# Scheduling of the adaLN side jobs in the gate/up tile loop of `ffn`

A Trainium2 kernel in Tile, reviewed for correctness before it was run.

## The reference

~~~python
import jax, jax.numpy as jnp
from jax import lax
import numpy as np
D_MODEL = 1024
BATCH = 1
SEQ = 256
DEPTH = 1
ATTN_HEADS = 8
ATTN_WIDTH = D_MODEL // 2
ATTN_HEAD_DIM = ATTN_WIDTH // ATTN_HEADS
MLSTM_HEADS = 4
MLSTM_WIDTH = D_MODEL - ATTN_WIDTH
MLSTM_HEAD_DIM = MLSTM_WIDTH // MLSTM_HEADS
IN_COLS = 3 * ATTN_WIDTH + 2 * MLSTM_WIDTH
CONV_WIDTH = 4
MLSTM_CHUNK = 64
MOBA_BLOCK = 256
MOBA_TOPK = 3
MOBA_QCHUNK = 32
D_FF = ((8 * D_MODEL // 3 + 127) // 128) * 128
N_MOD = 9
EPS = 1e-6
kernel_name = 'hymba_moba_mlstm_macaron_adaln'
def rmsnorm(x, g):
    xf = x.astype(jnp.float32)
    y = xf * lax.rsqrt(jnp.mean(xf * xf, axis=-1, keepdims=True) + EPS)
    return (y * g.astype(jnp.float32)).astype(x.dtype)
def modulate(h, shift, scale):
    return h * (1 + scale) + shift
def swiglu(h, w_gate, w_up, w_down):
    return (jax.nn.silu(h @ w_gate) * (h @ w_up)) @ w_down
def causal_depthwise_conv(x, w, b):
    C = x.shape[-1]
    out = lax.conv_general_dilated(x, w[:, None, :], window_strides=(1,),
                                   padding=((CONV_WIDTH - 1, 0),),
                                   dimension_numbers=('NWC', 'WIO', 'NWC'),
                                   feature_group_count=C)
    return out + b
def moba_attention(q, k, v):
    B, H, S, d = q.shape
    s_pad = -(-S // MOBA_BLOCK) * MOBA_BLOCK
    pad = s_pad - S
    if pad:
        padw = ((0, 0), (0, 0), (0, pad), (0, 0))
        q, k, v = jnp.pad(q, padw), jnp.pad(k, padw), jnp.pad(v, padw)
    nb = s_pad // MOBA_BLOCK
    topk = min(MOBA_TOPK, nb)
    k_blocks = k.reshape(B, H, nb, MOBA_BLOCK, d)
    v_blocks = v.reshape(B, H, nb, MOBA_BLOCK, d)
    k_mean = jnp.mean(k_blocks.astype(jnp.float32), axis=3)
    gate = jnp.einsum('bhsd,bhnd->bhsn', q.astype(jnp.float32), k_mean)
    q_block = jnp.arange(s_pad) // MOBA_BLOCK
    fully_past = jnp.arange(nb)[None, :] < q_block[:, None]
    gate = jnp.where(fully_past, gate, -jnp.inf)
    top_val, top_idx = lax.top_k(gate, topk)
    sel_valid = jnp.isfinite(top_val)
    n_chunks = s_pad // MOBA_QCHUNK
    def to_chunks(a):
        return jnp.moveaxis(a.reshape(B, H, n_chunks, MOBA_QCHUNK, *a.shape[3:]), 2, 0)
    b_idx = jnp.arange(B)[:, None, None]
    h_idx = jnp.arange(H)[None, :, None]
    scale = d ** -0.5
    n_sel = topk * MOBA_BLOCK
    def attend_chunk(args):
        q_c, idx_c, valid_c, ci = args
        blk = ci * MOBA_QCHUNK // MOBA_BLOCK
        flat = idx_c.reshape(B, H, MOBA_QCHUNK * topk)
        k_sel = k_blocks[b_idx, h_idx, flat].reshape(B, H, MOBA_QCHUNK, n_sel, d)
        v_sel = v_blocks[b_idx, h_idx, flat].reshape(B, H, MOBA_QCHUNK, n_sel, d)
        s_sel = jnp.einsum('bhqd,bhqnd->bhqn', q_c, k_sel).astype(jnp.float32) * scale
        s_sel = jnp.where(jnp.repeat(valid_c, MOBA_BLOCK, axis=-1), s_sel, -jnp.inf)
        k_own = lax.dynamic_index_in_dim(k_blocks, blk, axis=2, keepdims=False)
        v_own = lax.dynamic_index_in_dim(v_blocks, blk, axis=2, keepdims=False)
        s_own = jnp.einsum('bhqd,bhkd->bhqk', q_c, k_own).astype(jnp.float32) * scale
        q_pos = ci * MOBA_QCHUNK + jnp.arange(MOBA_QCHUNK)
        k_pos = blk * MOBA_BLOCK + jnp.arange(MOBA_BLOCK)
        s_own = jnp.where(k_pos[None, :] <= q_pos[:, None], s_own, -jnp.inf)
        p = jax.nn.softmax(jnp.concatenate([s_sel, s_own], axis=-1), axis=-1).astype(v.dtype)
        return (jnp.einsum('bhqn,bhqnd->bhqd', p[..., :n_sel], v_sel)
                + jnp.einsum('bhqk,bhkd->bhqd', p[..., n_sel:], v_own))
    out = lax.map(attend_chunk, (to_chunks(q), to_chunks(top_idx), to_chunks(sel_valid),
                                 jnp.arange(n_chunks)))
    out = jnp.moveaxis(out, 0, 2).reshape(B, H, s_pad, d)
    return out[:, :, :S]
def mlstm_chunkwise(q, k, v, i_pre, log_f):
    B, H, S, d = q.shape
    L = MLSTM_CHUNK
    nc = S // L
    def chunks(a):
        return jnp.moveaxis(a.reshape(B, H, nc, L, *a.shape[3:]), 2, 0)
    qc, kc, vc, ic = chunks(q), chunks(k), chunks(v), chunks(i_pre)
    bc = jnp.cumsum(chunks(log_f), axis=-1)
    causal = jnp.tril(jnp.ones((L, L), dtype=bool))
    def step(carry, xs):
        C, n, m = carry
        q_, k_, v_, i_, b_ = xs
        log_d = jnp.where(causal, b_[..., :, None] - b_[..., None, :] + i_[..., None, :], -jnp.inf)
        log_inter = b_ + m[..., None]
        m_t = jnp.maximum(log_inter, jnp.max(log_d, axis=-1))
        w_intra = jnp.exp(log_d - m_t[..., None])
        w_inter = jnp.exp(log_inter - m_t)
        s = jnp.einsum('bhtd,bhsd->bhts', q_, k_) * w_intra
        num = (jnp.einsum('bhts,bhsv->bhtv', s, v_)
               + w_inter[..., None] * jnp.einsum('bhvk,bhtk->bhtv', C, q_))
        den = jnp.sum(s, axis=-1) + w_inter * jnp.einsum('bhk,bhtk->bht', n, q_)
        h = num / jnp.maximum(jnp.abs(den), jnp.exp(-m_t))[..., None]
        b_last = b_[..., -1]
        log_g = b_last[..., None] - b_ + i_
        m_new = jnp.maximum(b_last + m, jnp.max(log_g, axis=-1))
        w_g = jnp.exp(log_g - m_new[..., None])
        decay = jnp.exp(b_last + m - m_new)
        C = decay[..., None, None] * C + jnp.einsum('bhsv,bhsk->bhvk', v_ * w_g[..., None], k_)
        n = decay[..., None] * n + jnp.einsum('bhs,bhsk->bhk', w_g, k_)
        return (C, n, m_new), h
    init = (jnp.zeros((B, H, d, d), jnp.float32), jnp.zeros((B, H, d), jnp.float32),
            jnp.zeros((B, H), jnp.float32))
    _, h = lax.scan(step, init, (qc, kc, vc, ic, bc))
    return jnp.moveaxis(h, 0, 2).reshape(B, H, S, d)
def hybrid_mixer(h, w_in, conv_w, conv_b, w_q_m, w_k_m, w_v_m, w_if, b_if,
                 mlstm_norm, mlstm_skip, attn_norm, w_out):
    B, S, _ = h.shape
    proj = h @ w_in
    q_a, k_a, v_a, x_m, z = jnp.split(
        proj, [ATTN_WIDTH, 2 * ATTN_WIDTH, 3 * ATTN_WIDTH, 3 * ATTN_WIDTH + MLSTM_WIDTH], axis=-1)
    def heads_a(t):
        return t.reshape(B, S, ATTN_HEADS, ATTN_HEAD_DIM).transpose(0, 2, 1, 3)
    o_a = moba_attention(heads_a(q_a), heads_a(k_a), heads_a(v_a))
    o_a = rmsnorm(o_a.transpose(0, 2, 1, 3).reshape(B, S, ATTN_WIDTH), attn_norm)
    x_conv = jax.nn.silu(causal_depthwise_conv(x_m, conv_w, conv_b))
    def headwise(t, w):
        return jnp.einsum('bshd,hde->bshe', t.reshape(B, S, MLSTM_HEADS, MLSTM_HEAD_DIM), w)
    q_m = headwise(x_conv, w_q_m)
    k_m = headwise(x_conv, w_k_m)
    v_m = headwise(x_m, w_v_m)
    gates = (jnp.concatenate([q_m, k_m, v_m], axis=-1).reshape(B, S, 3 * MLSTM_WIDTH) @ w_if
             + b_if).astype(jnp.float32)
    i_pre = gates[..., :MLSTM_HEADS].transpose(0, 2, 1)
    log_f = jax.nn.log_sigmoid(gates[..., MLSTM_HEADS:]).transpose(0, 2, 1)
    to_h = lambda t: t.transpose(0, 2, 1, 3).astype(jnp.float32)
    h_m = mlstm_chunkwise(to_h(q_m), to_h(k_m) * MLSTM_HEAD_DIM ** -0.5, to_h(v_m), i_pre, log_f)
    h_m = h_m.transpose(0, 2, 1, 3)
    mu = jnp.mean(h_m, axis=-1, keepdims=True)
    var = jnp.mean(jnp.square(h_m - mu), axis=-1, keepdims=True)
    h_m = ((h_m - mu) * lax.rsqrt(var + EPS)).reshape(B, S, MLSTM_WIDTH)
    h_m = h_m * mlstm_norm.astype(jnp.float32)
    o_m = (h_m.astype(h.dtype) + mlstm_skip * x_conv) * jax.nn.silu(z)
    return jnp.concatenate([o_a, o_m], axis=-1) @ w_out
def setup_inputs(seed: int = 0) -> dict:
    key = jax.random.key(seed)
    ks = jax.random.split(key, 32)
    L, D, F = DEPTH, D_MODEL, D_FF
    H, W, dh = MLSTM_HEADS, MLSTM_WIDTH, MLSTM_HEAD_DIM
    def nrm(k, shape, scale):
        return jax.random.normal(k, shape, jnp.float32) * scale
    b_if = jnp.concatenate([nrm(ks[15], (L, H), 0.1),
                            jnp.broadcast_to(jnp.linspace(3.0, 6.0, H, dtype=jnp.float32), (L, H))
                            + nrm(ks[16], (L, H), 0.1)], axis=-1)
    return {
        'x': nrm(ks[0], (BATCH, SEQ, D), 1.0),
        'c': nrm(ks[1], (BATCH, D), 1.0),
        'w_ada': nrm(ks[2], (L, D, N_MOD * D), 0.2 * D ** -0.5),
        'b_ada': nrm(ks[3], (L, N_MOD * D), 0.02),
        'ffn1_norm': 1.0 + nrm(ks[4], (L, D), 0.02),
        'ffn1_w_gate': nrm(ks[5], (L, D, F), D ** -0.5),
        'ffn1_w_up': nrm(ks[6], (L, D, F), D ** -0.5),
        'ffn1_w_down': nrm(ks[7], (L, F, D), F ** -0.5),
        'mix_norm': 1.0 + nrm(ks[8], (L, D), 0.02),
        'w_in': nrm(ks[9], (L, D, IN_COLS), D ** -0.5),
        'conv_w': nrm(ks[10], (L, CONV_WIDTH, W), CONV_WIDTH ** -0.5),
        'conv_b': nrm(ks[11], (L, W), 0.02),
        'w_q_m': nrm(ks[12], (L, H, dh, dh), dh ** -0.5),
        'w_k_m': nrm(ks[13], (L, H, dh, dh), dh ** -0.5),
        'w_v_m': nrm(ks[14], (L, H, dh, dh), dh ** -0.5),
        'w_if': nrm(ks[17], (L, 3 * W, 2 * H), 0.1 * (3 * W) ** -0.5),
        'b_if': b_if,
        'mlstm_norm': 1.0 + nrm(ks[18], (L, W), 0.02),
        'mlstm_skip': 1.0 + nrm(ks[19], (L, W), 0.02),
        'attn_norm': 1.0 + nrm(ks[20], (L, ATTN_WIDTH), 0.02),
        'w_out': nrm(ks[21], (L, D, D), D ** -0.5),
        'ffn2_norm': 1.0 + nrm(ks[22], (L, D), 0.02),
        'ffn2_w_gate': nrm(ks[23], (L, D, F), D ** -0.5),
        'ffn2_w_up': nrm(ks[24], (L, D, F), D ** -0.5),
        'ffn2_w_down': nrm(ks[25], (L, F, D), F ** -0.5),
        'final_norm': 1.0 + nrm(ks[26], (D,), 0.02),
    }
def reference(x, c, w_ada, b_ada, ffn1_norm, ffn1_w_gate, ffn1_w_up, ffn1_w_down,
              mix_norm, w_in, conv_w, conv_b, w_q_m, w_k_m, w_v_m, w_if, b_if,
              mlstm_norm, mlstm_skip, attn_norm, w_out,
              ffn2_norm, ffn2_w_gate, ffn2_w_up, ffn2_w_down, final_norm):
    B = x.shape[0]
    for l in range(DEPTH):
        mod = (c @ w_ada[l] + b_ada[l]).reshape(B, N_MOD, D_MODEL)
        sh1, sc1, g1, sh2, sc2, g2, sh3, sc3, g3 = [mod[:, None, i] for i in range(N_MOD)]
        h = modulate(rmsnorm(x, ffn1_norm[l]), sh1, sc1)
        x = x + 0.5 * (1 + g1) * swiglu(h, ffn1_w_gate[l], ffn1_w_up[l], ffn1_w_down[l])
        h = modulate(rmsnorm(x, mix_norm[l]), sh2, sc2)
        x = x + (1 + g2) * hybrid_mixer(h, w_in[l], conv_w[l], conv_b[l], w_q_m[l], w_k_m[l],
                                        w_v_m[l], w_if[l], b_if[l], mlstm_norm[l], mlstm_skip[l],
                                        attn_norm[l], w_out[l])
        h = modulate(rmsnorm(x, ffn2_norm[l]), sh3, sc3)
        x = x + 0.5 * (1 + g3) * swiglu(h, ffn2_w_gate[l], ffn2_w_up[l], ffn2_w_down[l])
    return rmsnorm(x, final_norm)
_first_inputs = setup_inputs
def setup_inputs(seed=0):
    import zlib
    import numpy as np
    out = dict(_first_inputs(seed))
    spreads = {}
    factors = {'ffn1_norm': 5.329,
     'mix_norm': 3.33,
     'conv_b': 4.685,
     'w_if': 2.945,
     'mlstm_norm': 56.2,
     'mlstm_skip': 23.765,
     'attn_norm': 46.352,
     'ffn2_norm': 28.831,
     'final_norm': 7.863}
    for name, (base, spread) in spreads.items():
        noise = np.random.default_rng([zlib.crc32(name.encode()), seed]).standard_normal(out[name].shape)
        drawn = base * np.exp(spread * noise) if base else spread * noise
        out[name] = __import__('jax').numpy.asarray(drawn.astype(out[name].dtype))
    for name, factor in factors.items():
        out[name] = (out[name] * factor).astype(out[name].dtype)
    return out
_narrow_inputs = setup_inputs
def setup_inputs(seed=0):
    out = dict(_narrow_inputs(seed))
    wider = {'mlstm_norm': 3.69, 'mlstm_skip': 3.53, 'attn_norm': 10.08, 'final_norm': 3.12}
    for name, times in wider.items():
        mean = out[name].mean()
        out[name] = (mean + times * (out[name] - mean)).astype(out[name].dtype)
    return out
_drawn_inputs = setup_inputs
def setup_inputs(seed=0):
    import zlib
    import numpy as np
    out = dict(_drawn_inputs(seed))
    spreads = {}
    factors = {}
    for name, (base, spread) in spreads.items():
        noise = np.random.default_rng([zlib.crc32(name.encode()), seed]).standard_normal(out[name].shape)
        drawn = base * np.exp(spread * noise) if base else spread * noise
        out[name] = __import__('jax').numpy.asarray(drawn.astype(out[name].dtype))
    for name, factor in factors.items():
        out[name] = (out[name] * factor).astype(out[name].dtype)
    return out
~~~

## The kernel before

This version read memory that it had not written, or went out of bounds:

~~~text
RuntimeError: Attempt to read data for sbuf tensor sh1_137 (id: 26) accessed memory that's uninitialized
~~~

~~~python
from contextlib import ExitStack
import numpy as np
import concourse.bass as bass
import concourse.tile as tile
from concourse import mybir
from concourse._compat import with_exitstack
from concourse.masks import make_identity
F32 = mybir.dt.float32
F32R = mybir.dt.float32r
BF16 = mybir.dt.bfloat16
AF = mybir.ActivationFunctionType
ALU = mybir.AluOpType
AX = mybir.AxisListType
P = 128
T = 256
D = 1024
ND = 8
NF = 22
NFA = (8, 0, 3)
W = T + 2
NH = 4
AH = 8
EPS = 1e-6
NEG = -1e30
C_BADA = 0
C_N1 = 72
C_N2 = 80
C_N3 = 88
C_NF = 96
C_CW = 104
C_CB = 120
C_MN = 124
C_SK = 128
C_AN = 132
C_BIF = 136
NSM = 137
@with_exitstack
def layer(ctx: ExitStack, tc: tile.TileContext, i, out: bass.AP):
    nc = tc.nc
    act, dve, pool, pe, sp = nc.scalar, nc.vector, nc.gpsimd, nc.tensor, nc.sync
    cst = ctx.enter_context(tc.tile_pool(name="cst", bufs=1))
    wp = ctx.enter_context(tc.tile_pool(name="wp", bufs=1))
    tmp = ctx.enter_context(tc.tile_pool(name="tmp", bufs=3))
    psp = ctx.enter_context(tc.tile_pool(name="psp", bufs=1, space=bass.MemoryType.PSUM))
    cnt = [0]
    def nm(s):
        cnt[0] += 1
        return f"{s}_{cnt[0]}"
    BANKS = {"b": 2, "m": 3, "a": 3}
    def bank(tag):
        return psp.tile([P, 512], F32, tag=tag, name=nm("ps" + tag), bufs=BANKS[tag])
    def t256(tag="t", dt=F32, bufs=2):
        return tmp.tile([P, T], dt, tag=tag, name=nm(tag), bufs=bufs)
    def as32(ap):
        return ap.bitcast(F32)
    def const(shape, dt, name):
        return cst.tile(shape, dt, tag=name, name=name)
    def dma(out, in_):
        return tc.keep_in_program_order(sp.dma_start(out, in_))
    def tables(name):
        tc.keep_in_program_order(act.preload_act_table_set(name))
    c_row = wp.tile([1, D], F32, tag="ada", name="c_row", bufs=3)
    x_sb = const([P, ND, T], F32, "x")
    sm = const([P, NSM], F32, "sm")
    dma(c_row, i["c"])
    dma(x_sb[:, 0:4], i["x"][:, 0:4])
    dma(x_sb[:, 4:8], i["x"][:, 4:8])
    dma(sm, i["small"])
    eps_t = const([P, 1], F32, "eps")
    dve.memset(eps_t, EPS)
    tables("natural_log_exp_and_others")
    ones_m = const([P, P], F32, "ones_m")
    dve.memset(ones_m, 1.0 / D)
    ones_1 = const([1, P], F32, "ones_1")
    dve.memset(ones_1, 1.0)
    ident = const([P, P], F32, "ident")
    make_identity(nc, ident)
    pw = bank("a")
    for _ in range(5):
        pe.matmul(pw[:, 0:P], ident, ident, start=True, stop=True)
    c_bc = const([P, D], F32, "c_bc")
    for k in range(2):
        pc = bank("m")
        pe.matmul(pc, ones_1, c_row[:, k * 512:(k + 1) * 512], start=True, stop=True)
        act.activation(c_bc[:, k * 512:(k + 1) * 512], pc, AF.Copy)
    ident_b = const([P, P], BF16, "ident_b")
    make_identity(nc, ident_b)
    maskq = const([P, P], BF16, "maskq")
    pool.memset(maskq, 0.0)
    pool.affine_select(out=maskq, in_=maskq, compare_op=ALU.is_ge, fill=NEG, base=0,
                       pattern=[[-1, P]], channel_multiplier=1)
    maskt = const([P, T], F32, "maskt")
    pool.memset(maskt, 0.0)
    pool.affine_select(out=maskt, in_=maskt, compare_op=ALU.is_ge, fill=NEG, base=0,
                       pattern=[[1, T]], channel_multiplier=-1)
    ohc = const([P, NH, NH], F32, "ohc")
    pool.memset(ohc, 0.0)
    for h in range(NH):
        pool.memset(ohc[:, h, h:h + 1], 1.0)
    oh32 = const([36, NH, P], F32, "oh32")
    pool.memset(oh32, 0.0)
    for base in (0, 32):
        pool.affine_select(out=oh32, in_=oh32, compare_op=ALU.not_equal, fill=1.0, base=base,
                           pattern=[[1, NH], [0, P]], channel_multiplier=-1)
    ohr = const([36, NH, P], F32R, "ohr")
    dve.tensor_copy(ohr, oh32)
    SP = 1024
    def load(src, cuts=1):
        n = src.shape[-1]
        raw = wp.tile([P, 2048], F32, tag="raw", name=nm("raw"), bufs=4)
        for k in range(cuts):
            dma(raw[:, k * n // cuts:(k + 1) * n // cuts], src[:, k * n // cuts:(k + 1) * n // cuts])
        return raw[:, 0:n]
    def split(raw):
        parts = []
        n = raw.shape[-1]
        for b in range(0, n, SP):
            m = min(SP, n - b)
            hi = wp.tile([P, SP], F32R, tag="whi", name=nm("whi"), bufs=5)
            lo = wp.tile([P, SP], F32R, tag="wlo", name=nm("wlo"), bufs=5)
            src = raw[:, b:b + m]
            act.activation(hi[:, 0:m], src, AF.Copy)
            dve.tensor_tensor(lo[:, 0:m], src, as32(hi[:, 0:m]), ALU.subtract)
            parts.append((hi, lo))
        return parts
    def part(w, b0, n):
        hi, lo = w[b0 // SP]
        b0 %= SP
        return hi[:, b0:b0 + n], lo[:, b0:b0 + n]
    def mm3(ps, w, b0, xh, xl, start, stop):
        hi, lo = part(w, b0, P)
        pe.matmul(ps, hi, xh, start=start, stop=False, skip_group_check=True)
        pe.matmul(ps, lo, xh, start=False, stop=False, skip_group_check=True)
        pe.matmul(ps, hi, xl, start=False, stop=stop, skip_group_check=True)
    mod = const([P, 72], F32, "mod")
    b1 = const([P, 72], F32, "b1")
    dve.tensor_scalar(b1, sm[:, 0:72], 1.0, None, ALU.add)
    gs = [const([P, ND], F32, f"gs{k}") for k in range(3)]
    sh = [const([P, ND], F32, f"sh{k}") for k in range(3)]
    gt = [const([P, ND], F32, f"gt{k}") for k in range(3)]
    NCOL = [C_N1, C_N2, C_N3]
    def ada(col, on_pool=False):
        t = wp.tile([P, D], F32, tag="ada", name=nm("ada"), bufs=3)
        dma(t, i["ada"][col])
        if on_pool:
            pr = wp.tile([P, D], F32, tag="prod", name=nm("prod"), bufs=1)
            pool.tensor_tensor(pr, t, c_bc, ALU.mult)
            junk = wp.tile([P, D], BF16, tag="junk2", name=nm("junk"), bufs=1)
            act.activation(junk, pr, AF.Copy, accum_out=mod[:, col:col + 1])
        else:
            junk = wp.tile([P, D], BF16, tag="junk", name=nm("junk"), bufs=1)
            dve.scalar_tensor_tensor(junk, t, 1.0, c_bc, ALU.mult, ALU.mult,
                                     accum_out=mod[:, col:col + 1])
    def ada_norm_fin(k, a, b):
        s0 = 24 * k
        dve.tensor_tensor(sh[k][:, a:b], mod[:, s0 + a:s0 + b], sm[:, s0 + a:s0 + b], ALU.add)
        t = tmp.tile([P, ND], F32, tag="fin", name=nm("fin"), bufs=2)
        dve.tensor_tensor(t[:, a:b], mod[:, s0 + 8 + a:s0 + 8 + b], b1[:, s0 + 8 + a:s0 + 8 + b], ALU.add)
        dve.tensor_tensor(gs[k][:, a:b], t[:, a:b], sm[:, NCOL[k] + a:NCOL[k] + b], ALU.mult)
    def ada_gate_fin(k):
        s0 = 24 * k + 16
        dve.tensor_tensor(gt[k], mod[:, s0:s0 + 8], b1[:, s0:s0 + 8], ALU.add)
        if k != 1:
            dve.tensor_scalar(gt[k], gt[k], 0.5, None, ALU.mult)
    def norm_jobs(k, on_pool=False):
        r = [lambda c=c: ada(24 * k + c, on_pool or c % 2) for c in range(16)]
        return r + [lambda: ada_norm_fin(k, 0, 8)]
    def gate_jobs(k, on_pool=False):
        r = [lambda c=c: ada(24 * k + 16 + c, on_pool or c % 2) for c in range(8)]
        return r + [lambda: ada_gate_fin(k)]
    def newton(r0, v, shape, tag):
        q = tmp.tile(shape, F32, tag="nw" + tag, name=nm("nw"), bufs=1)
        dve.scalar_tensor_tensor(q, r0, -0.5, r0, ALU.mult, ALU.mult)
        dve.tensor_tensor(q, q, v, ALU.mult)
        dve.scalar_tensor_tensor(r0, q, 1.5, r0, ALU.add, ALU.mult)
    def rstd_of(parts, scale=1.0, tag="m", pre=True):
        ps = bank(tag)[:, 0:T]
        for n, s in enumerate(parts):
            pe.matmul(ps, ones_m, s, start=(n == 0), stop=(n == len(parts) - 1))
        v = t256("rv", bufs=1)
        dve.tensor_scalar(v, ps, scale, EPS, ALU.mult, ALU.add)
        r = t256("rr", bufs=2)
        l = t256("rl", bufs=1)
        if pre:
            tables("natural_log_exp_and_others")
        act.activation(l, ps, AF.Ln, bias=eps_t, scale=scale)
        act.activation(r, l, AF.Exp, scale=-0.5)
        newton(r, v, [P, T], "x")
        return r
    hh = const([P, ND, W], F32R, "hh")
    hl = const([P, ND, W], F32R, "hl")
    def norm_h(k, d, r):
        t = t256("ht")
        dve.scalar_tensor_tensor(t, x_sb[:, d], gs[k][:, d:d + 1], r, ALU.mult, ALU.mult)
        act.activation(hh[:, d, 0:T], t, AF.Identity, bias=sh[k][:, d:d + 1])
        dve.scalar_tensor_tensor(hl[:, d, 0:T], t, sh[k][:, d:d + 1], as32(hh[:, d, 0:T]), ALU.add, ALU.subtract)
    def pre_h(k, d):
        act.activation(hh[:, d, 0:T], x_sb[:, d], AF.Copy, scale=gs[k][:, d:d + 1])
        dve.scalar_tensor_tensor(hl[:, d, 0:T], x_sb[:, d], gs[k][:, d:d + 1], as32(hh[:, d, 0:T]),
                                 ALU.mult, ALU.subtract)
    def pre_shift(k):
        for c in range(2):
            act.activation(hh[:, :, T + c], sh[k], AF.Copy)
            dve.tensor_tensor(hl[:, :, T + c], sh[k], as32(hh[:, :, T + c]), ALU.subtract)
    def hilo(hi, lo, src):
        act.activation(hi, src, AF.Copy)
        dve.tensor_tensor(lo, src, as32(hi), ALU.subtract)
    acc = const([P, T], F32, "acc")
    def add_sq(d, eng):
        s = t256("sq", bufs=3)
        act.activation(s, x_sb[:, d], AF.Square)
        if d == 0:
            eng.tensor_copy(acc, s)
        elif d < ND - 1:
            eng.tensor_tensor(acc, acc, s, ALU.add)
        return s
    def residual(d, ps, g, k):
        dve.scalar_tensor_tensor(x_sb[:, d], ps, g[:, d:d + 1], x_sb[:, d], ALU.mult, ALU.add)
        if k is None:
            s = add_sq(d, pool)
            pool.tensor_scalar(fin_u[0][:, d], x_sb[:, d], sm[:, C_NF + d:C_NF + d + 1], None, ALU.mult)
            return s
        if d == ND - 1:
            s = add_sq(d, pool)
            pre_h(k, d)
        else:
            pre_h(k, d)
            s = add_sq(d, pool)
        return s
    fin_u = [None]
    def finish(gh, gl, ft, g, u):
        s = t256("sl")
        act.activation(s, g, AF.Silu)
        m = t256("gm")
        dve.tensor_tensor(m, s, u, ALU.mult)
        hilo(gh[:, ft], gl[:, ft], m)
    def finish_pre(gh, gl, ft, g, u, r):
        c = tmp.tile([P, 1], F32, tag="col", name=nm("col"), bufs=3)
        act.activation(c, g[:, T:T + 1], AF.Copy)
        t = t256("ht")
        dve.tensor_tensor(t, r, g[:, 0:T], ALU.mult)
        s = t256("sl")
        act.activation(s, t, AF.Silu, bias=c)
        t2 = t256("ht")
        dve.tensor_tensor(t2, r, u[:, 0:T], ALU.mult)
        m = t256("gm")
        dve.scalar_tensor_tensor(m, t2, u[:, T:T + 1], s, ALU.add, ALU.mult)
        hilo(gh[:, ft], gl[:, ft], m)
    ring = ["b", "m", "a", "b", "m", "a", "m", "a"]
    def ffn(k, src, side, nxt):
        guA, guB, dn = src
        nfa = NFA[k]
        with tc.tile_pool(name=f"g{k}", bufs=1) as gp:
            gh = gp.tile([P, NF, T], F32R, name=f"gh{k}")
            gl = gp.tile([P, NF, T], F32R, name=f"gl{k}")
            if k == 0:
                ps = [bank(t) for t in ring]
                r = r1
                for d in range(ND):
                    ada(d, d > 0)
                    ada(8 + d)
                    raw = load(guA[d], 2 if d == 0 else 1)
                    ada_norm_fin(0, d, d + 1)
                    norm_h(k, d, r)
                    w = split(raw)
                    for ft in range(nfa):
                        for g in range(2):
                            b0 = (ft * 2 + g) * P
                            mm3(ps[ft][:, g * T:(g + 1) * T], w, b0, hh[:, d, 0:T], hl[:, d, 0:T],
                                start=(d == 0 and g == 0), stop=(d == ND - 1))
                late = [lambda ft=ft: finish(gh, gl, ft, ps[ft][:, 0:T], ps[ft][:, T:2 * T]) for ft in range(nfa)]
            else:
                ps = [bank(t) for t in ("a", "a", "a", "m", "b", "b")]
                for d in range(ND):
                    if d % 2 == 0:
                        w = split(load(guA[d // 2]))
                    for n in range(6):
                        mm3(ps[n][:, 0:W], w, (d % 2 * 6 + n) * P, hh[:, d], hl[:, d],
                            start=(d == 0), stop=(d == ND - 1))
                r = rstd_of([acc, nxt_sq[0]])
                for d in range(ND):
                    norm_h(k, d, r)
                late = [lambda ft=ft: finish_pre(gh, gl, ft, ps[2 * ft], ps[2 * ft + 1], r) for ft in range(nfa)]
            for ft in range(nfa, NF):
                if late:
                    late.pop(0)()
                w = split(load(guB[ft - nfa]))
                if late:
                    late.pop(0)()
                else:
                    side()
                pb = bank(ring[ft % 8])
                for d in range(ND):
                    for g in range(2):
                        b0 = (d * 2 + g) * P
                        mm3(pb[:, g * T:(g + 1) * T], w, b0, hh[:, d, 0:T], hl[:, d, 0:T],
                            start=(d == 0 and g == 0), stop=(d == ND - 1))
                finish(gh, gl, ft, pb[:, 0:T], pb[:, T:2 * T])
            if nxt is not None:
                pre_shift(nxt)
            w = None
            for d in range(ND):
                pd = bank(ring[d % 8])
                for ft in range(NF):
                    b = d * NF + ft
                    if b % 16 == 0:
                        side()
                        w = split(load(dn[b // 16]))
                    mm3(pd[:, 0:T], w, (b % 16) * P, gh[:, ft], gl[:, ft],
                        start=(ft == 0), stop=(ft == NF - 1))
                nxt_sq[0] = residual(d, pd[:, 0:T], gt[k], nxt)
    nxt_sq = [None]
    def sider(jobs, n):
        def side():
            for _ in range(n):
                if jobs:
                    jobs.pop(0)()
        return side
    sqs = []
    for d in range(ND):
        s = t256("sq", bufs=3) if d % 2 else t256("gm")
        if d % 2:
            dve.tensor_tensor(s, x_sb[:, d], x_sb[:, d], ALU.mult)
        else:
            act.activation(s, x_sb[:, d], AF.Square)
        sqs.append(s)
    r1 = rstd_of(sqs, pre=False)
    jobs = gate_jobs(0) + norm_jobs(1) + gate_jobs(1)
    ffn(0, (i["guA1"], i["guB1"], i["dn1"]), sider(jobs, 2), 1)
    while jobs:
        jobs.pop(0)()
    with tc.tile_pool(name="mix", bufs=1) as mp:
        mixer(tc, nc, i, mp, locals())
    with tc.tile_pool(name="fin", bufs=1) as fp:
        u = fin_u[0] = fp.tile([P, ND, T], F32, name="u_out")
        jobs = gate_jobs(2)
        ffn(2, (i["guA2"], i["guB2"], i["dn2"]), sider(jobs, 1), None)
        r = rstd_of([acc, nxt_sq[0]])
        for d in range(ND):
            (pool if d in (2, 5) else dve).tensor_tensor(u[:, d], u[:, d], r, ALU.mult)
            if d % 2 == 1:
                sp.dma_start(out[:, d - 1:d + 1], u[:, d - 1:d + 1])
def mixer(tc, nc, i, mp, L):
    act, dve, pool, pe, sp = nc.scalar, nc.vector, nc.gpsimd, nc.tensor, nc.sync
    nm, bank, t256, as32, dma = L["nm"], L["bank"], L["t256"], L["as32"], L["dma"]
    load, split, part, mm3, hilo = L["load"], L["split"], L["part"], L["mm3"], L["hilo"]
    sm, hh, hl, tmp, eps_t = L["sm"], L["hh"], L["hl"], L["tmp"], L["eps_t"]
    norm_h, residual, newton, rstd_of = L["norm_h"], L["residual"], L["newton"], L["rstd_of"]
    ident, ident_b, maskq, maskt, ohc, ohr = (L[k] for k in ("ident", "ident_b", "maskq", "maskt", "ohc", "ohr"))
    acc, nxt_sq = L["acc"], L["nxt_sq"]
    def mt(shape, name, dt=F32, tag=None, bufs=1):
        return mp.tile(shape, dt, name=nm(name), tag=tag or name, bufs=bufs)
    raws = [load(i["wxm"][c]) for c in range(2)]
    wT = mt([P, 12, P], "wT", tag="B")
    dma(wT, i["wmT"])
    wv = mt([P, NH, P], "wv")
    dma(wv, i["wv_m"])
    wif = mt([P, 12, 40], "wif")
    dma(wif, i["wif"])
    r = rstd_of([acc, nxt_sq[0]])
    px = [bank(t) for t in ("b", "b", "a", "a")]
    for c in range(2):
        w = split(raws[c])
        for d4 in range(4):
            d = c * 4 + d4
            for h in range(NH):
                mm3(px[h][:, 0:W], w, d4 * 512 + h * P, hh[:, d], hl[:, d], start=(d == 0), stop=(d == 7))
    for d in range(ND):
        norm_h(1, d, r)
    jobs = L["norm_jobs"](2, True)
    def side(n):
        for _ in range(n):
            if jobs:
                jobs.pop(0)()
    pg = bank("m")
    for h in range(NH):
        pe.matmul(pg[:, h * 40:(h + 1) * 40], wT[:, h], wif[:, h * 3], start=(h == 0), stop=False,
                  skip_group_check=True)
        pe.matmul(pg[:, h * 40:(h + 1) * 40], wT[:, 4 + h], wif[:, h * 3 + 1], start=False, stop=True,
                  skip_group_check=True)
        pe.matmul(pg[:, 160 + h * 40:160 + (h + 1) * 40], wT[:, 8 + h], wif[:, h * 3 + 2], start=False,
                  stop=True, skip_group_check=True)
    wg = mt([P, 8, 40], "wg")
    act.activation(wg, pg[:, 0:320], AF.Copy)
    pqk = bank("m")
    for h in range(NH):
        pe.matmul(pqk[:, h * P:(h + 1) * P], wT[:, h], wT[:, 4 + h], start=(h == 0), stop=(h == NH - 1),
                  skip_group_check=True)
    wqk = mt([P, NH, P], "wqk")
    act.activation(wqk, pqk, AF.Copy, scale=float(P) ** -0.5)
    vmean = mt([P, NH], "vmean")
    dve.tensor_reduce(vmean, wv, AX.X, ALU.add)
    dve.tensor_scalar(vmean, vmean, 1.0 / P, None, ALU.mult)
    for h in range(NH):
        dve.tensor_scalar(wv[:, h], wv[:, h], vmean[:, h:h + 1], None, ALU.subtract)
    xm = mt([P, NH, T + 3], "xm", tag="A")
    dve.memset(xm[:, :, 0:3], 0.0)
    xc = mt([P, NH, T], "xc")
    for h in range(NH):
        col = tmp.tile([P, 1], F32, tag="col", name=nm("col"), bufs=3)
        act.activation(col, px[h][:, T:T + 1], AF.Copy)
        t = t256("ht")
        dve.tensor_tensor(t, r, px[h][:, 0:T], ALU.mult)
        act.activation(xm[:, h, 3:T + 3], t, AF.Identity, bias=col)
        cv = t256("gm")
        cw = C_CW + h * 4
        act.activation(cv, xm[:, h, 0:T], AF.Identity, bias=sm[:, C_CB + h:C_CB + h + 1], scale=sm[:, cw:cw + 1])
        for k in range(1, 4):
            dve.scalar_tensor_tensor(cv, xm[:, h, k:k + T], sm[:, cw + k:cw + k + 1], cv, ALU.mult, ALU.add)
        act.activation(xc[:, h], cv, AF.Silu)
    pgt = bank("m")
    for h in range(NH):
        pe.matmul(pgt[0:40, 0:T], wg[:, 4 + h], xm[:, h, 3:T + 3], start=(h == 0), stop=False,
                  skip_group_check=True)
        pe.matmul(pgt[0:40, 0:T], wg[:, h], xc[:, h], start=False, stop=(h == NH - 1), skip_group_check=True)
    gi = mt([NH, T], "gi", tag="R0")
    gf = mt([NH, T], "gf", tag="R1")
    act.activation(gf, pgt[32:36, 0:T], AF.Identity, bias=sm[32:36, C_BIF:C_BIF + 1])
    act.activation(gi, pgt[0:4, 0:T], AF.Identity, bias=sm[0:4, C_BIF:C_BIF + 1])
    ee = mt([NH, T], "ee", tag="R2")
    dve.scalar_tensor_tensor(ee, gf, -1.0, gf, ALU.mult, ALU.min)
    act.activation(ee, ee, AF.Exp)
    u1 = mt([NH, T], "u1", tag="R3")
    dve.tensor_scalar(u1, ee, 1.0, None, ALU.add)
    lg = mt([NH, T], "lg", tag="R4")
    act.activation(lg, u1, AF.Ln)
    dve.scalar_tensor_tensor(u1, u1, -1.0, ee, ALU.add, ALU.subtract)
    dve.tensor_tensor(lg, lg, u1, ALU.subtract)
    dve.scalar_tensor_tensor(gf, gf, 0.0, lg, ALU.min, ALU.subtract)
    F = mt([NH, T], "F", tag="R2")
    dve.tensor_tensor_scan(F, gf, gf, 0.0, ALU.add, ALU.bypass)
    na = mt([NH, T], "na", tag="R3")
    dve.tensor_tensor(na, F, gi, ALU.subtract)
    nM = mt([NH, T], "nM", tag="R4")
    dve.tensor_tensor_scan(nM, na, na, 0.0, ALU.min, ALU.bypass)
    em = mt([NH, T], "em", tag="R1")
    dve.tensor_tensor(em, nM, F, ALU.subtract)
    act.activation(em, em, AF.Exp)
    rows = mt([36, T], "rows", F32R)
    dve.tensor_scalar(rows, maskt[0:36], 0.0, None, ALU.mult)
    def spread(src):
        act.activation(rows[0:4], src, AF.Copy)
        dve.tensor_tensor(rows[32:36], src, as32(rows[0:4]), ALU.subtract)
    pa = bank("m")
    for s in range(2):
        pe.matmul(pa[:, s * 4:s * 4 + 4], na[:, s * P:(s + 1) * P], ident[0:4, 0:4], start=(s == 0), stop=(s == 1),
                  skip_group_check=True)
    nac = mt([P, 8], "nac")
    dve.tensor_copy(nac, pa[:, 0:8])
    spread(nM)
    vm = mt([P, 2, NH, P], "vm")
    for s in range(2):
        pv = bank("m")
        for h in range(NH):
            pe.matmul(pv[:, h * P:(h + 1) * P], xm[:, h, 3 + s * P:3 + (s + 1) * P], wv[:, h],
                      start=(h == 0), stop=(h == NH - 1), skip_group_check=True)
        act.activation(vm[:, s], pv, AF.Copy)
    prow = bank("m")
    cn = mt([P, NH, T], "cn")
    for h in range(NH):
        pq = bank("m")
        pe.matmul(pq[:, 0:T], wqk[:, h], xc[:, h], start=True, stop=False, skip_group_check=True)
        pe.matmul(pq[:, T:2 * T], ohr[:, h], rows, start=False, stop=True, skip_group_check=True)
        qk = t256("qk")
        act.activation(qk, pq[:, 0:T], AF.Copy)
        wE = mt([P, 384], "wE", bufs=2)
        for s in range(2):
            n = T - s * P
            dve.scalar_tensor_tensor(wE[:, s * T:s * T + n], pq[:, T + s * P:2 * T], nac[:, s * 4 + h:s * 4 + h + 1],
                                     maskt[:, 0:n], ALU.subtract, ALU.min)
        act.activation(wE, wE, AF.Exp)
        pS = bank("m")
        pe.matmul(pS[:, 0:T], xc[:, h, 0:P], qk, start=True, stop=False, skip_group_check=True)
        pe.matmul(pS[:, T:384], xc[:, h, P:T], qk[:, P:T], start=False, stop=True, skip_group_check=True)
        dve.tensor_tensor(wE, wE, pS[:, 0:384], ALU.mult)
        pn = bank("m")
        pe.matmul(pn[:, 0:T], vm[:, 0, h], wE[:, 0:T], start=True, stop=False, skip_group_check=True)
        pe.matmul(pn[:, P:T], vm[:, 1, h], wE[:, T:384], start=False, stop=True, skip_group_check=True)
        pe.matmul(prow[0:4, 0:T], ohc[:, h], wE[:, 0:T], start=(h == 0), stop=False, skip_group_check=True)
        pe.matmul(prow[0:4, P:T], ohc[:, h], wE[:, T:384], start=False, stop=(h == NH - 1), skip_group_check=True)
        act.activation(cn[:, h], pn[:, 0:T], AF.Copy)
        s = t256("sq", bufs=3)
        act.activation(s, pn[:, 0:T], AF.Square)
        pe.matmul(prow[0:4, T:2 * T], ohc[:, h], s, start=False, stop=(h == NH - 1), skip_group_check=True)
    dd = mt([NH, T], "dd", tag="R2")
    dve.tensor_copy(dd, prow[0:4, 0:T])
    dve.scalar_tensor_tensor(dd, dd, -1.0, dd, ALU.mult, ALU.max)
    dve.tensor_tensor(dd, dd, em, ALU.max)
    rd = mt([NH, T], "rd", tag="R0")
    dve.reciprocal(rd, dd)
    vv = mt([NH, T], "vv", tag="R2")
    dve.scalar_tensor_tensor(vv, prow[0:4, T:2 * T], 1.0 / P, rd, ALU.mult, ALU.mult)
    dve.tensor_tensor(vv, vv, rd, ALU.mult)
    dve.tensor_scalar(vv, vv, EPS, None, ALU.add)
    rs = mt([NH, T], "rs", tag="R1")
    act.activation(rs, vv, AF.Ln)
    act.activation(rs, rs, AF.Exp, scale=-0.5)
    newton(rs, vv, [NH, T], "r")
    dve.tensor_tensor(rs, rs, rd, ALU.mult)
    spread(rs)
    sc = 64 ** -0.5
    qa = mt([P, 4, T], "qa", tag="B")
    ka = mt([P, 4, T], "ka")
    va = mt([P, 2, 512], "va")
    oa = mt([P, 4, T + 3], "oa", tag="A")
    prs = {}
    def qk_pair(j):
        w = split(load(i["wqk"][j]))
        pb = bank("b")
        for d in range(8):
            for g in range(2):
                b0 = (d * 2 + g) * P
                mm3(pb[:, g * T:(g + 1) * T], w, b0, hh[:, d, 0:T], hl[:, d, 0:T],
                    start=(d == 0 and g == 0), stop=(d == 7))
        act.activation(qa[:, j], pb[:, 0:T], AF.Copy)
        act.activation(ka[:, j], pb[:, T:2 * T], AF.Copy)
    def scores(j):
        ps = [bank("a"), bank("a")]
        for e in range(2):
            rows = slice(e * 64, e * 64 + 64)
            pe.matmul(ps[e][:, 0:P], qa[rows, j, 0:P], ka[rows, j, 0:P], start=True, stop=False,
                      skip_group_check=True)
            pe.matmul(ps[e][:, P:384], qa[rows, j, P:T], ka[rows, j], start=False, stop=False,
                      skip_group_check=True)
        for e in range(2):
            pe.matmul(ps[e][:, 0:P], ident_b, maskq, start=False, stop=True, skip_group_check=True)
            pe.matmul(ps[e][:, T:384], ident_b, maskq, start=False, stop=True, skip_group_check=True)
        mx = tmp.tile([P, 4], F32, tag="mx", name=nm("mx"), bufs=2)
        for e in range(2):
            dve.tensor_reduce(mx[:, e:e + 1], ps[e][:, 0:P], AX.X, ALU.max, negate=True)
            dve.tensor_reduce(mx[:, 2 + e:3 + e], ps[e][:, P:384], AX.X, ALU.max, negate=True)
        dve.tensor_scalar(mx, mx, sc, None, ALU.mult)
        pr = mt([P, 2, 384], "pr", bufs=2)
        su = tmp.tile([P, 4], F32, tag="su", name=nm("su"), bufs=2)
        ri = tmp.tile([P, 4], F32, tag="ri", name=nm("ri"), bufs=2)
        for e in range(2):
            act.activation(pr[:, e, 0:P], ps[e][:, 0:P], AF.Exp, bias=mx[:, e:e + 1], scale=sc,
                           accum_out=su[:, e:e + 1])
            act.activation(pr[:, e, P:384], ps[e][:, P:384], AF.Exp, bias=mx[:, 2 + e:3 + e], scale=sc,
                           accum_out=su[:, 2 + e:3 + e])
        dve.reciprocal(ri, su)
        for e in range(2):
            dve.tensor_scalar(pr[:, e, 0:P], pr[:, e, 0:P], ri[:, e:e + 1], None, ALU.mult)
            dve.tensor_scalar(pr[:, e, P:384], pr[:, e, P:384], ri[:, 2 + e:3 + e], None, ALU.mult)
        prs[j] = pr
    def values(c):
        w = split(load(i["wv"][c]))
        pb = bank("b")
        for d in range(8):
            hi, lo = part(w, d * T, T)
            for s in range(2):
                ss = slice(s * P, (s + 1) * P)
                o = pb[:, s * T:(s + 1) * T]
                pe.matmul(o, hh[:, d, ss], hi, start=(d == 0 and s == 0), stop=False, skip_group_check=True)
                pe.matmul(o, hh[:, d, ss], lo, start=False, stop=False, skip_group_check=True)
                pe.matmul(o, hl[:, d, ss], hi, start=False, stop=(d == 7), skip_group_check=True)
        act.activation(va[:, :, c * T:(c + 1) * T], pb.rearrange("p (s c) -> p s c", s=2), AF.Copy)
    def weigh(j):
        pr = prs[j]
        po = bank("b")
        for e in range(2):
            h = j * 2 + e
            rows = slice(e * 64, e * 64 + 64)
            pt = bank("a")
            for b in range(3):
                pe.transpose(pt[:, b * P:(b + 1) * P], pr[:, e, b * P:(b + 1) * P], ident)
            pT = mt([P, 384], "pT", bufs=2)
            act.activation(pT, pt[:, 0:384], AF.Copy)
            vs = slice(h * 64, h * 64 + 64)
            pe.matmul(po[rows, 0:T], va[:, 0, vs], pT[:, 0:T], start=True, stop=False, skip_group_check=True)
            pe.matmul(po[rows, P:T], va[:, 1, vs], pT[:, T:384], start=False, stop=True, skip_group_check=True)
        act.activation(oa[:, j, 0:T], po[:, 0:T], AF.Copy)
    zs = mt([P, NH, T], "zs")
    def z_pair(j):
        w = split(load(i["wz"][j]))
        pb = bank("b")
        for d in range(8):
            for g in range(2):
                b0 = (d * 2 + g) * P
                mm3(pb[:, g * T:(g + 1) * T], w, b0, hh[:, d, 0:T], hl[:, d, 0:T],
                    start=(d == 0 and g == 0), stop=(d == 7))
        act.activation(zs[:, 2 * j:2 * j + 2], pb, AF.Silu)
    qk_pair(0)
    side(2)
    scores(0)
    qk_pair(1)
    side(2)
    scores(1)
    values(0)
    side(2)
    weigh(0)
    qk_pair(2)
    side(2)
    scores(2)
    values(1)
    side(2)
    weigh(1)
    qk_pair(3)
    side(2)
    scores(3)
    z_pair(0)
    side(2)
    weigh(2)
    z_pair(1)
    side(9)
    weigh(3)
    mh, ml = hh, hl
    for h in range(NH):
        t1 = t256("ht")
        dve.scalar_tensor_tensor(t1, cn[:, h], sm[:, C_MN + h:C_MN + h + 1], zs[:, h], ALU.mult, ALU.mult)
        t2 = t256("gm")
        dve.scalar_tensor_tensor(t2, xc[:, h], sm[:, C_SK + h:C_SK + h + 1], zs[:, h], ALU.mult, ALU.mult)
        pb = bank("m")
        pe.matmul(pb[:, 0:T], ohr[:, h], rows, start=True, stop=True)
        dve.tensor_tensor(t1, t1, pb[:, 0:T], ALU.mult)
        dve.tensor_tensor(t1, t1, t2, ALU.add)
        hilo(mh[:, 4 + h, 0:T], ml[:, 4 + h, 0:T], t1)
    acc2 = mt([P, T], "acc2")
    for j in range(4):
        s = t256("sq", bufs=3)
        act.activation(s, oa[:, j, 0:T], AF.Square)
        if j == 0:
            pool.tensor_copy(acc2, s)
        elif j < 3:
            pool.tensor_tensor(acc2, acc2, s, ALU.add)
    r2 = rstd_of([acc2, s], 2.0, "a")
    for j in range(4):
        t1 = t256("ht")
        dve.scalar_tensor_tensor(t1, oa[:, j, 0:T], sm[:, C_AN + j:C_AN + j + 1], r2, ALU.mult, ALU.mult)
        hilo(mh[:, j, 0:T], ml[:, j, 0:T], t1)
    po = [bank(t) for t in ("b", "b", "m", "m")]
    for n, c in enumerate((2, 3, 0, 1)):
        w = split(load(i["wout"][c]))
        for k2 in range(2):
            k = c * 2 + k2
            for d in range(8):
                mm3(po[d // 2][:, (d % 2) * T:(d % 2 + 1) * T], w, (k2 * 8 + d) * P, mh[:, k, 0:T], ml[:, k, 0:T],
                    start=(n == 0 and k2 == 0 and d % 2 == 0), stop=(n == 3 and k2 == 1))
    side(99)
    L["pre_shift"](2)
    for d in range(8):
        nxt_sq[0] = residual(d, po[d // 2][:, (d % 2) * T:(d % 2 + 1) * T], L["gt"][1], 2)
def _pack(a):
    f = np.float32
    def c(x):
        return np.ascontiguousarray(x)
    def cols(v):
        return v.reshape(-1, P).T
    r = {}
    r["x"] = c(a["x"][0].T.reshape(ND, P, T).transpose(1, 0, 2))
    r["c"] = c(a["c"].reshape(1, D))
    r["ada"] = c(a["w_ada"][0].T.reshape(72, P, D))
    sm = np.zeros((P, NSM), f)
    sm[:, 0:72] = cols(a["b_ada"][0])
    sm[:, C_N1:C_N1 + 8] = cols(a["ffn1_norm"][0])
    sm[:, C_N2:C_N2 + 8] = cols(a["mix_norm"][0])
    sm[:, C_N3:C_N3 + 8] = cols(a["ffn2_norm"][0])
    sm[:, C_NF:C_NF + 8] = cols(a["final_norm"])
    sm[:, C_CW:C_CW + 16] = a["conv_w"][0].reshape(4, NH, P).transpose(2, 1, 0).reshape(P, 16)
    sm[:, C_CB:C_CB + 4] = cols(a["conv_b"][0])
    sm[:, C_MN:C_MN + 4] = cols(a["mlstm_norm"][0])
    sm[:, C_SK:C_SK + 4] = cols(a["mlstm_skip"][0])
    sm[:, C_AN:C_AN + 4] = cols(a["attn_norm"][0])
    sm[0:4, C_BIF] = a["b_if"][0][0:4]
    sm[32:36, C_BIF] = a["b_if"][0][4:8]
    r["small"] = sm
    for n, k, nfa, per in (("1", "ffn1", NFA[0], 1), ("2", "ffn2", NFA[2], 2)):
        gu = np.stack([a[f"{k}_w_gate"][0], a[f"{k}_w_up"][0]])
        gu = gu.reshape(2, ND, P, NF, P)
        ga = gu[:, :, :, :nfa].transpose(1, 2, 3, 0, 4).reshape(ND // per, per, P, nfa * 2 * P)
        r["guA" + n] = c(ga.transpose(0, 2, 1, 3).reshape(ND // per, P, -1))
        r["guB" + n] = c(gu[:, :, :, nfa:].transpose(3, 2, 1, 0, 4).reshape(NF - nfa, P, 2048))
        dn = a[f"{k}_w_down"][0].reshape(NF, P, ND, P).transpose(2, 0, 1, 3)
        r["dn" + n] = c(dn.reshape(11, 16, P, P).transpose(0, 2, 1, 3).reshape(11, P, 2048))
    wi = a["w_in"][0].reshape(ND, P, 20, P)
    def kouter(w):
        return c(w.reshape(2, 4, P, 512).transpose(0, 2, 1, 3).reshape(2, P, 2048))
    r["wqk"] = c(np.stack([wi[:, :, 0:4], wi[:, :, 4:8]]).transpose(3, 2, 1, 0, 4).reshape(4, P, 2048))
    r["wv"] = c(wi[:, :, 8:12].reshape(ND, P, 2, T).transpose(2, 1, 0, 3).reshape(2, P, 2048))
    r["wxm"] = kouter(wi[:, :, 12:16])
    r["wz"] = c(wi[:, :, 16:20].reshape(ND, P, 2, 2, P).transpose(2, 1, 0, 3, 4).reshape(2, P, 2048))
    r["wout"] = c(a["w_out"][0].reshape(4, 2, P, D).transpose(0, 2, 1, 3).reshape(4, P, 2048))
    q, k, v = a["w_q_m"][0], a["w_k_m"][0], a["w_v_m"][0]
    wm = np.concatenate([q.transpose(0, 2, 1), k.transpose(0, 2, 1), v.transpose(0, 2, 1)])
    r["wmT"] = c(wm.transpose(1, 0, 2))
    r["wv_m"] = c(v.transpose(1, 0, 2))
    wif = np.zeros((P, 12, 40), f)
    w = a["w_if"][0].reshape(12, P, 8).transpose(1, 0, 2)
    wif[:, :, 0:4] = w[:, :, 0:4]
    wif[:, :, 32:36] = w[:, :, 4:8]
    r["wif"] = wif
    return r
def kernel(**inputs):
    import concourse.bacc as bacc
    from concourse.bass_utils import run_bass_kernel_spmd
    arrays = _pack({k: np.asarray(v) for k, v in inputs.items()})
    nc = bacc.Bacc("TRN2", target_bir_lowering=False, num_devices=1)
    ins = {k: nc.dram_tensor("in_" + k, v.shape, mybir.dt.from_np(v.dtype), kind="ExternalInput").ap()
           for k, v in arrays.items()}
    out = nc.dram_tensor("out", (P, ND, T), F32, kind="ExternalOutput").ap()
    with tile.TileContext(nc) as tc:
        layer(tc, ins, out)
    r = run_bass_kernel_spmd(nc, [{"in_" + k: v for k, v in arrays.items()}], core_ids=[0])
    o = r.results[0]["out"]
    return np.ascontiguousarray(o.transpose(2, 1, 0).reshape(1, T, D))
~~~

## The change

The adaLN modulation columns are computed as small side jobs threaded between the FFN's weight tiles, so that their DMA and reduction work hides behind the matmuls. The edit gives every trip of the gate/up loop its `side()` call, including the trips that still drain deferred `finish` work from the `late` list. The next layer's shift and scale vectors are then complete when `pre_shift(nxt)` and `pre_h` use them before and during the down projection.

~~~diff
--- before.py
+++ after.py
@@ -286,10 +286,9 @@
                     late.pop(0)()
                 w = split(load(guB[ft - nfa]))
                 if late:
                     late.pop(0)()
-                else:
-                    side()
+                side()
                 pb = bank(ring[ft % 8])
                 for d in range(ND):
                     for g in range(2):
                         b0 = (d * 2 + g) * P
~~~

## The check

The check is the build for the chip, then a run in the instruction-level simulator with its race detector on. The run must end, and the outputs must be finite and agree with the reference within bounds. The ways it can end:

A. it passes
B. a data race: two accesses to the same memory (SBUF, PSUM or DRAM) that nothing orders, a PSUM bank conflict among them
C. a semaphore race: a wait that different increments can meet, or an increment or clear that is not ordered with a wait and can change what the wait sees
D. deadlock or hang: instructions wait on each other for ever, whether the build finds the cycle, the simulator stops, or the run times out
E. NaN or inf turns up in an output or on the way
F. wrong values: finite, but they differ from the reference by more than the check allows
G. a read of memory that was never written or still holds another tile's data, or an access out of bounds
H. the build refuses the kernel: no space, an operand or instruction that the hardware rules do not allow, or a check of the builder such as low-precision accumulation
I. the chip stops the program with an error

## The review, before the run

**Job count, first FFN.** `gate_jobs(0)` has 9 entries, `norm_jobs(1)` 17 and `gate_jobs(1)` 9, so there are 35 in all. `ada_norm_fin(1, 0, 8)`, the only writer of `sh[1]` and `gs[1]`, is entry 26.
- `sider(jobs, 2)` pops two entries per call.
- With `NFA[0] = 8` the loop `for ft in range(nfa, NF)` runs 14 trips, and `late` (8 entries, two per trip) lasts four of them.
- The old `else` therefore gave 10 calls and 20 jobs, so `pre_shift(1)` read `sh[1]` before any write. This matches the reported error.
- Now 14 calls run 28 jobs. Entry 26 runs in trip 13 (ft = 20), before `pre_shift(nxt)`.
- `gt[0]` (entry 9) is ready in trip 5, before the first `residual`.
- The 7 remaining jobs fit in the 11 `side()` calls of the down loop, so `gt[1]` exists before the mixer's residual.

**Other modulation vectors.** In the mixer, `norm_jobs(2, True)` has 17 jobs against 7×2 + 9 = 23 pops, plus `side(99)`, all before `pre_shift(2)`. In `ffn(2)`, the 9 gate jobs at one per call end by the ninth of 19 trips, before `gt[2]` is read.

**Slots in the changed trips.** A side job uses only `ada` (3), `prod`, `junk` and `junk2` (1 each), and no PSUM. SP takes raw, ada, ada in code order, and each slot is freed by earlier compute. No earlier compute waits for a later DMA.

**PSUM in `ffn(0)`.** The eight accumulators fill all banks. At ft = 8, `bank("b")` waits for `finish(0)`, popped earlier in the same trip. Later trips drain two accumulators for each bank they take.

**PSUM in `ffn(2)`, the place of least trust.** `ps[4]` and `ps[5]` hold both `b` banks. At ft = 3, `ring[3]` is `b`, yet `finish_pre(2)` is popped only in trip ft = 4, after `finish(3)` in the code.
- The tag order puts `finish(3)`'s `sl` tile ahead of the `sl` tile of `finish_pre(2)`, which suggests a cycle.
- `ps[4]` has only two evacuating readers: `act.activation(c, g[:, T:T + 1], AF.Copy)` and `dve.tensor_tensor(t, r, g[:, 0:T], ALU.mult)`.
- Those write `col` and `ht`, and `finish(3)` uses neither tag. They can run early and free one `b` bank, so the chain opens. The edit does not alter this.

**Accumulation flags.** Banks shared by two outputs set `start` on the first matmul only (`d == 0 and g == 0`, `d % 2 == 0`, `h == 0` for `prow`). The other half finds its bits clear and overwrites, as the PSUM page of the Trainium skill describes. In `weigh`, the two starts lie in different quadrants.

**Reuse of `hh`/`hl`.** Columns T and T+1 are written only by `pre_shift`. `norm_h`, `pre_h` and `hilo` write `0:T`. The full-width reads in the mixer and in `ffn(2)` each follow their own `pre_shift`. Tile orders the overwrites after the matmul reads.

**Mixer tags.** `A` (`xm`, `oa`), `B` (`wT`, `qa`) and `R0` to `R4` each have their last read before the next tile's first write. `prow` takes its `m` slot at its first matmul, and the other two rotate among `pq`, `pS` and `pn`.

**Space.** Summed by hand, the mixer is the peak at about 207 KiB per partition against about 208. This is tight, and the edit allocates nothing new.

**Numerics.** Apart from the BF16 `ident_b` and `maskq` and the one-hot `ohr`, every matmul operand keeps its hi/lo split or stays fp32. Scaling by `r` after the matmul and adding the shift column is algebraically exact. MoBA has one block at length 256, so causal attention is equivalent. The masks stay finite (`NEG`, and `NEG * 0`). The edit moves jobs without changing any arithmetic.

The remaining risk is code after the old stopping point, which the reported failure does not vouch for.

Chances: A 0.81, B 0.02, C 0.01, D 0.05, E 0.01, F 0.05, G 0.03, H 0.01, I 0.01.

Forecast: A

## The result

The version passed the check.

## Why

**The count that decides.** In `ffn(0)` the job list is `gate_jobs(0) + norm_jobs(1) + gate_jobs(1)`, with 9, 17 and 9 entries. The closing `ada_norm_fin(1, 0, 8)`, which alone writes `sh[1]` and `gs[1]`, is entry 26.

`NFA[0] = 8` gives 14 trips, ft = 8 to 21. The eight `late` entries are popped two per trip in ft = 8 to 11.

- **Before:** `side()` sat under `else`, so only ft = 12 to 21 called it. Ten calls of two ran 20 jobs. `pre_shift(nxt)` then executed `act.activation(hh[:, :, T + c], sh[k], AF.Copy)` on a tile with no earlier write. The recorded error names `sh1_137`, which fits this count.
- **After:** 14 calls run 28 jobs. Entry 26 falls in call 13, ft = 20, one trip before the loop ends. From there Tile's read-after-write tracking orders the write of `sh[1]` before the read.

**A second early read was closed too.** In the old order the down loop's `side()` at b = 0 and b = 16 reached job 24. The first `residual`, after b = 21, would then have run `pre_h(1, 0)` on an unwritten `gs[1]`. Entry 26 would have come only at b = 32. That read was not reached in any run shown; it follows from the count.

**The margin is small.** The norm section ends at 26 of 28 jobs. Three slips would bring back the early read; none was run:
- `sider(jobs, 1)` would run 14 jobs in the loop.
- Placing `gate_jobs(1)` before `norm_jobs(1)` would make the finishing job entry 35.
- Two fewer trips of the loop would run only 24 jobs.

**Other consumers.** `gt[0]` is entry 9, run in call 5 (ft = 12), before any `residual`. The seven jobs left after the loop fit in the first four of the eleven `side()` calls of the down loop, and `while jobs:` would catch any remainder. In `ffn(2)` the nine gate jobs end by ft = 11.

**What the added calls load.** Trips ft = 8 to 11 of `ffn(0)` now carry two `ada` jobs each, and trip ft = 3 of `ffn(2)` now carries one. They take slots of `ada`, `prod`, `junk` and `junk2` and no PSUM bank. SP issues their DMAs in code order with the weight loads, so a stuck `ada` slot would stall the next `load`. It does not stick: besides the tile, its readers need `c_bc`, their own scratch tiles and a column of `mod`, and none of these waits for a later DMA.

**PSUM at the same place.** In `ffn(0)`, `bank("b")` at ft = 8 needs the bank of `ps[0]`, and `finish(0)` was popped earlier in that trip. In `ffn(2)` at ft = 3, `bank("b")` needs the bank of `ps[4]`. Its readers, the `col` copy and the first `ht` product of `finish_pre(2)`, come later in the code, at ft = 4. They share no tag with `finish(3)`, so they may be scheduled ahead. Had the gate half been read through `sl` or `gm`, tag order would have put them behind `finish(3)`, which needs the very bank in question.

**What is not settled.** The pass shows that the `ffn(2)` bank is obtained, but not by which schedule. It shows agreement within bounds, but not the size of the error.

## On a chip

"ScalarE: Activation LUTs" in the Trainium skill reports `exp` off by up to 165 ULP as measured on inputs in [1, 2), and by up to 187 ULP as computed from the tables over [-10, 10]. The Newton step covers only the reciprocal square roots, not the `Exp` of the softmax or of the mLSTM weights. Whether the simulator models those tables, and how fast the kernel runs on the chip, is not shown.

## The review in hindsight

The review forecast A, and the version passed. The deciding step was the count "Now 14 calls run 28 jobs. Entry 26 runs in trip 13 (ft = 20), before `pre_shift(nxt)`". It first reproduced the old failure from the same numbers, 20 jobs against entry 26, so the explanation was tied to the printed error before it was used on the new code.

Checking the remaining modulation consumers and the slots used by the moved jobs covered the main ways in which the edit itself could do harm. The least-trusted place, the `b` bank in `ffn(2)`, was resolved by reading which tags the two readers of `ps[4]` write.

One omission is real but harmless: the account of the old failure mentions only `pre_shift(1)`. The first `pre_h(1, 0)` would also have read `gs[1]` too early, and it had to be fixed by the same count.

The closing remark that the old failure vouches for nothing after its stopping point is also slightly too broad. Slot deadlocks are found at build, so if the old error came from the simulator, the old build had already allocated slots for the whole kernel, `ffn(2)` included. That holds for the old order of the side jobs; the edit changes the order, so it is evidence and not proof for the new build.

## What to carry to other kernels

When work is spread as side jobs over a loop, count calls times jobs per call on the branches actually taken, and compare that with the position of the job that writes each later-read tile. Tile's own tracking orders a read after a write only if the write comes first in the code, so a consumer traced before its producer can read unwritten memory or an older value. When a change adds calls to trips that had none, check the slots, banks and in-order DMA queue that those trips already use, and list every consumer of the late tile rather than only the one the error names.
